# A change to a kernel

A Trainium2 kernel in raw Bass. Each change is traced through the code before it is run; then its result is given, and at the end why.

## The inputs

From the reference program:

~~~python
D_MODEL = 1024
BATCH = 1
SEQ = 512
DEPTH = 1
DEC_BATCH = 8
DEC_SEQ = 4
PAST_LEN = 2048
PAGE_SIZE = 128
POOL_WINDOWS = (2, 4, 8, 16)
N_POOL_GROUPS = len(POOL_WINDOWS)
POOL_GROUP = D_MODEL // 8
POOL_WIDTH = N_POOL_GROUPS * POOL_GROUP
POOL_BUF = max(POOL_WINDOWS) - 1
N_HEADS = 8
N_KV_HEADS = 2
HEAD_DIM = 64
GROUP = N_HEADS // N_KV_HEADS
Q_WIDTH = N_HEADS * HEAD_DIM
KV_WIDTH = N_KV_HEADS * HEAD_DIM
WINDOW = 128
ROPE_THETA = 10000.0
N_BRANCH = 2
IN_WIDTH = POOL_WIDTH + Q_WIDTH + 2 * KV_WIDTH + N_BRANCH * D_MODEL
D_FF = ((8 * D_MODEL // 3 + 127) // 128) * 128
ALPHA = (2.0 * DEPTH) ** 0.25
BETA = (8.0 * DEPTH) ** -0.25
LN_EPS = 1e-5
NEG_INF = -1e30
kernel_name = "hybrid_pool_swa_macaron_deepnorm_step"
_drawn_inputs = setup_inputs
def setup_inputs(seed: int = 0) -> dict:
    key = jax.random.key(seed)
    ks = jax.random.split(key, 32)
    f32 = jnp.float32
    wb = min(WINDOW, PAST_LEN)
    def nrm(k, shape, scale):
        return jax.random.normal(k, shape, f32) * scale
    L = DEPTH
    return {
        "x_prompt": nrm(ks[0], (BATCH, SEQ, D_MODEL), 1.0),
        "x_sample": nrm(ks[1], (DEC_BATCH, DEC_SEQ, D_MODEL), 1.0),
        "cache_pool_u": nrm(ks[2], (L, DEC_BATCH, POOL_BUF, POOL_WIDTH), 1.0),
        "cache_k_win": nrm(ks[3], (L, DEC_BATCH, wb, N_KV_HEADS, HEAD_DIM), 1.0),
        "cache_v_win": nrm(ks[4], (L, DEC_BATCH, wb, N_KV_HEADS, HEAD_DIM), 1.0),
        "w_in": nrm(ks[5], (L, D_MODEL, IN_WIDTH), D_MODEL ** -0.5),
        "pool_w_grp": nrm(ks[6], (L, N_POOL_GROUPS, POOL_GROUP, POOL_GROUP), POOL_GROUP ** -0.5),
        "pool_scale": 1.0 + nrm(ks[7], (L, POOL_WIDTH), 0.1),
        "attn_sinks": nrm(ks[8], (L, N_HEADS), 0.5),
        "w_pool_out": nrm(ks[9], (L, POOL_WIDTH, D_MODEL), POOL_WIDTH ** -0.5),
        "w_attn_out": nrm(ks[10], (L, Q_WIDTH, D_MODEL), Q_WIDTH ** -0.5),
        "w_out": nrm(ks[11], (L, D_MODEL, D_MODEL), BETA * D_MODEL ** -0.5),
        "ffn1_w1": nrm(ks[12], (L, D_MODEL, D_FF), D_MODEL ** -0.5),
        "ffn1_w3": nrm(ks[13], (L, D_MODEL, D_FF), D_MODEL ** -0.5),
        "ffn1_w2": nrm(ks[14], (L, D_FF, D_MODEL), BETA * D_FF ** -0.5),
        "ffn2_w1": nrm(ks[15], (L, D_MODEL, D_FF), D_MODEL ** -0.5),
        "ffn2_w3": nrm(ks[16], (L, D_MODEL, D_FF), D_MODEL ** -0.5),
        "ffn2_w2": nrm(ks[17], (L, D_FF, D_MODEL), BETA * D_FF ** -0.5),
        "ln1_g": 1.0 + nrm(ks[18], (L, D_MODEL), 0.02),
        "ln1_b": nrm(ks[19], (L, D_MODEL), 0.02),
        "ln2_g": 1.0 + nrm(ks[20], (L, D_MODEL), 0.02),
        "ln2_b": nrm(ks[21], (L, D_MODEL), 0.02),
        "ln3_g": 1.0 + nrm(ks[22], (L, D_MODEL), 0.02),
        "ln3_b": nrm(ks[23], (L, D_MODEL), 0.02),
    }
def setup_inputs(seed=0):
    import zlib
    import numpy as np
    out = dict(_drawn_inputs(seed))
    spreads = {}
    factors = {'attn_sinks': 48.981,
     'ln1_g': 2.865,
     'ln1_b': 2.783,
     'ln2_g': 7.78,
     'ln2_b': 16.409,
     'ln3_g': 22.589,
     'ln3_b': 23.235}
    for name, (base, spread) in spreads.items():
        noise = np.random.default_rng([zlib.crc32(name.encode()), seed]).standard_normal(out[name].shape)
        drawn = base * np.exp(spread * noise) if base else spread * noise
        out[name] = __import__('jax').numpy.asarray(drawn.astype(out[name].dtype))
    for name, factor in factors.items():
        out[name] = (out[name] * factor).astype(out[name].dtype)
    return out
~~~

## The kernel

This version passes the check below. Parts that the changes do not touch are left out, as marked.

~~~python
from contextlib import ExitStack
import numpy as np
import concourse.bass as bass
from concourse import mybir
P = 128
D = 1024
KD = D // P
SEQ = 512
DB, DS = 8, 4
NS = DB * DS
T = SEQ + NS
C = T // 2
PAST = 2048
FF = 2816
KF = FF // P // 2
POOLW = 512
WINDOWS = (2, 4, 8, 16)
NG = len(WINDOWS)
BUF = 15
SEG = BUF + DS
LINE = BUF + SEQ + DB * SEG
H, KV, HD = 8, 2, 64
GQ = H // KV
WIN = 128
NBLK = SEQ // WIN
CTXK = DB * WIN
SKEYS = CTXK + NS
QOFF, KOFF = POOLW, POOLW + H * HD
VOFF, GOFF = KOFF + KV * HD, KOFF + 2 * KV * HD
ALPHA = 2.0 ** 0.25
EPS = 1e-5
THETA = 10000.0
NEG = -1e30
SLOTS = 4
RAWS = 4
LAG = 2
UP, DOWN = 2 * KF, KD
MIX1 = 42
FFN_UNITS = 2 * (UP + DOWN)
MIX_BASE = FFN_UNITS
WO_BASE = MIX_BASE + MIX1
FFN2_BASE = WO_BASE + KD
UNITS = FFN2_BASE + FFN_UNITS
F32 = mybir.dt.float32
F32R = mybir.dt.float32r
ALU = mybir.AluOpType
ACT = mybir.ActivationFunctionType
AX = mybir.AxisListType
U_V, U_K, U_Q, U_GA, U_PA, U_GB = 4, 5, 6, 10, 18, 26
TOK_TILES = [(0, 128, 0), (128, 128, 0), (256, 16, 0), (272, 128, 1), (400, 112, 1), (512, 32, 1)]
STAGES = {1: ["poolctx"], 1.5: ["kctx"], 6: ["uout"], 8: ["vkout"], 9: ["grp0"], 10: ["grp1"], 10.5: ["S0"],
          11.5: ["S1"], 13: ["T0"], 14: ["S2"], 14.5: ["PV0"], 15: ["T1"], 16: ["S3"], 16.5: ["PV1"], 17: ["T2"],
          18: ["PV2"], 19: ["Sa"], 20: ["Sb"], 21: ["T3"], 22.5: ["PV3"], 24: ["Ta"], 25: ["Tb"], 27: ["PVs"]}
POOLED_AT = {7: (3, 2), 8: (1, 0)}
EXP_AT = [11, 12, 14.5, 17, 21]
DIVIDE_AT = [12, 13, 15, 18, 23]
GROUPS = {"grp0": (3, 2), "grp1": (1, 0)}
ROUNDS = [name for step in sorted(STAGES) for name in STAGES[step]]
READS = {"poolctx": NG, "kctx": 2, "uout": 2, "grp0": 4, "grp1": 4, "vkout": 4, "Sa": 3, "Sb": 3, "Ta": 3, "Tb": 3,
         "T0": 2, "PVs": 1}
READS |= {f"S{n}": 4 for n in range(NBLK)} | {f"T{n}": 4 for n in range(1, NBLK)} | {f"PV{n}": 1 for n in range(NBLK)}
def freed(name):
    return sum(READS[r] for r in ROUNDS[:ROUNDS.index(name) + 1])
def freed_before(name):
    return freed(name) - READS[name]
def written(name):
    return ROUNDS.index(name) + 1
def is_proj(m):
    return U_PA <= m < U_GB or m >= U_GB and (m - U_GB) % 2 == 1
def program(nc, a, out):
    ctx = ExitStack()
    with ctx:
        def sb(name, shape, dt=F32, where=None):
            return (where or ctx).enter_context(nc.sbuf_tensor(name, shape, dt))
        def sem(name):
            return ctx.enter_context(nc.semaphore(name))
# ... lines 77 to 92 left out
        soft = sb("soft", [P, 2, 6, H])
        fsum = sb("fsum", [P, 2, C])
        stat = sb("stat", [P, 2, C])
        table = sb("table", [P, 3])
# ... lines 97 to 102 left out
        MAX, NEG_MAX, SINK, SUM, DEN, REC = range(6)
# ... lines 104 to 143 left out
        psum = ctx.enter_context(nc.psum_tensor("psum", [P, 8, 512], F32))
# ... lines 145 to 147 left out
        raw_in = [sem(f"raw_in{i}") for i in range(RAWS)]
        vec_in = sem("vec_in")
        vecs_done = sem("vecs_done")
        mixer_in = sem("mixer_in")
        hi_done = sem("hi_done")
        lo_done = sem("lo_done")
        mm_done = [sem(f"mm_done{c}") for c in range(2)]
        evac = [sem(f"evac{c}") for c in range(2)]
        hid_hi_done = [sem(f"hid_hi_done{c}") for c in range(2)]
        hid_done = [sem(f"hid_done{c}") for c in range(2)]
        y_done = [sem(f"y_done{c}") for c in range(2)]
        fsum_done = [sem(f"fsum_done{c}") for c in range(2)]
        shift_mm = [sem(f"shift_mm{c}") for c in range(2)]
        shift_done = [sem(f"shift_done{c}") for c in range(2)]
        dev_done = [sem(f"dev_done{c}") for c in range(2)]
        sq_done = [sem(f"sq_done{c}") for c in range(2)]
        sqsum_done = [sem(f"sqsum_done{c}") for c in range(2)]
        stats_done = [sem(f"stats_done{c}") for c in range(2)]
        var_done = [sem(f"var_done{c}") for c in range(2)]
        std_done = [sem(f"std_done{c}") for c in range(2)]
        center_done = [sem(f"center_done{c}") for c in range(2)]
        rec_done = [sem(f"rec_done{c}") for c in range(2)]
        norm_done = [sem(f"norm_done{c}") for c in range(2)]
        aff_step = sem("aff_step")
        aff_done = [sem(f"aff_done{c}") for c in range(2)]
        act_ready = [sem(f"act_ready{c}") for c in range(2)]
        turn_done = sem("turn_done")
        turn_read = sem("turn_read")
        in_hi_done = sem("in_hi_done")
        v_step = sem("v_step")
        win_step = sem("win_step")
        win_done = sem("win_done")
        q_new_done = sem("q_new_done")
        z_done = sem("z_done")
        poolz_done = sem("poolz_done")
        m_done = [sem(f"m_done{c}") for c in range(2)]
        att_mm = sem("att_mm")
        att_free = sem("att_free")
        neg_done = sem("neg_done")
        exp_done = sem("exp_done")
        prob_done = sem("prob_done")
        yout_done = sem("yout_done")
        yout_v_done = sem("yout_v_done")
        side_stored = sem("side_stored")
        stored = sem("stored")
        block = ctx.enter_context(nc.Block())
        def tok(c):
            return slice(c * C, c * C + C)
        def unit_kind(u):
            for base in (0, FFN2_BASE):
                if base <= u < base + FFN_UNITS:
                    return KD if (u - base) % (UP + DOWN) < UP else KF
            m = u - MIX_BASE
            return NG if m < MIX1 and is_proj(m) else KD
        def bank_of(u, c):
            if MIX_BASE <= u < FFN2_BASE:
                return 2 * c + u % 2
            return 4 * c + u % ring_of(u)
        def ring_of(u):
            return 2 if MIX_BASE - DOWN <= u < FFN2_BASE or u >= UNITS - DOWN else 4
        def stat_bank(l, c):
            return 7 if c else (2, 4, 2)[l]
        def sq_slot(c, o):
            return 4 * c + (o if o < 4 else 1 + (o - 4) % 3)
        def splits(b, s, upto=DOWN + LAG - 2):
            if b + DOWN not in (MIX_BASE, FFN2_BASE, UNITS):
                return [b + s + 2]
            if b + DOWN == UNITS:
                return [b + s + 2] if s + 2 < DOWN else []
            if s < DOWN:
                return [b + s + 2]
            return [] if s == DOWN else [b + DOWN + 2, b + DOWN + 3][:upto - DOWN - LAG + 3]
        SQ_OPS = KD - 2
        def sq_op(l, o):
            return SQ_OPS * l + max(o - 1, 1)
        def y_before(l):
            return (DOWN, 2 * DOWN, 4 * DOWN)[l]
        @block.sync
        def _(sp):
            def w_tiles(w, k0, kn):
                return w[0, k0 * P:(k0 + kn) * P, :].rearrange("(k p) n -> p k n", p=P)
            def load(slot, src, kn, cols):
                first = kn // 2 if kn <= KD else KD
                sp.dma_start(raw[:, slot, 0:first, :], src[:, 0:first, cols]).then_inc(raw_in[slot], 16)
                dst = raw[:, slot, first:kn, :] if kn <= KD else ext_raw[:, slot, :, :]
                sp.dma_start(dst, src[:, first:kn, cols]).then_inc(raw_in[slot], 16)
            def raw_free(u):
                if not isinstance(u, int) or u >= RAWS:
                    sp.wait_ge(lo_done, u - (RAWS - 1))
# ... lines 237 to 302 left out
        def _(pool):
            pool.wait_ge(x_in[-1], 16)
            for i, name in enumerate(("ln1_g", "ln1_b", "ln2_g", "ln2_b", "ln3_g", "ln3_b")):
                pool.dma_start(p0[i * KD:(i + 1) * KD, 0:P], a[name][0].rearrange("(k p) -> k p", p=P)) \
                    .then_inc(vec_in, 16)
            pool.dma_start(p0[6 * KD:VEC_ROWS, 0:P], a["pool_scale"][0].rearrange("(g p) -> g p", p=P)) \
                .then_inc(vec_in, 16)
            loads = [(mean_w[:, :], a["c_mean"]), (band[:, :], a["c_band"]), (smask[:, :], a["c_smask"]),
                     (sinks[:, :], a["attn_sinks"][0:1, :].broadcast_to([P, H]))]
            for j in range(GQ):
                src = a["attn_sinks"][0:1, :].rearrange("a (k j) -> a j k", j=GQ)[:, j, :]
                loads.append((sinks_s[j * NS:(j + 1) * NS, :], src.broadcast_to([NS, KV])))
            assert len(loads) == CONST_DMAS
            for dst, src in loads:
                pool.dma_start(dst, src, allow_slow_non_contiguous=True).then_inc(consts_in, 16)
            def norm_sums(l, c, o):
                if 1 <= o < KD - 1:
                    pool.wait_ge(y_done[c], y_before(l) + o + 1)
                    if o > 1:
                        pool.wait_ge(fsum_done[c], (KD - 2) * l + o - 1)
                    elif l:
                        pool.wait_ge(stats_done[c], l)
                    if o == 2:
                        pool.wait_ge(shift_mm[c], l + 1)
                    first = y[:, 0, tok(c)] if o == 1 else fsum[:, c, :]
                    pool.tensor_tensor(fsum[:, c, :], first, y[:, o, tok(c)], ALU.add).then_inc(fsum_done[c], 1)
                for k in range(1 if o == 3 else o, o + 1) if 3 <= o < KD - 1 else ():
                    pool.wait_ge(sq_done[c], sq_op(l, k))
                    if k > 1:
                        pool.wait_ge(sqsum_done[c], (KD - 2) * l + k - 1)
                    total = sq[:, 4 * c, :]
                    pool.tensor_tensor(total, total, sq[:, sq_slot(c, k), :], ALU.add).then_inc(sqsum_done[c], 1)
            def all_norm_sums(l):
                for s in range(DOWN + LAG):
                    norm_sums(l, 0, s)
                    norm_sums(l, 1, s - LAG)
            pool.wait_ge(mm_done[0], UP)
            for name, src, n in (("k_win_sample", "cache_k_win", WIN), ("v_win_sample", "cache_v_win", WIN),
                                 ("pool_u_sample", "cache_pool_u", BUF)):
                pool.dma_start(out[name][0, :, 0:n - DS], a[src][0, :, DS:n]).then_inc(side_stored, 16)
            all_norm_sums(0)
            pool.wait_ge(mm_done[0], FFN_UNITS)
            pool.wait_ge(mm_done[1], FFN_UNITS)
            pool.memset(line[:, :, 0:BUF], 0.0).then_inc(win_step, 1)
            pool.dma_start(uctx[0:DB * BUF, :], a["cache_pool_u"][0].rearrange("b t w -> (b t) w")) \
                .then_inc(mixer_in, 16)
            for i in range(2):
                pool.dma_start(kctx[i], a["cache_k_win"][0, 4 * i:4 * i + 4].rearrange("b t h d -> t b (h d)")) \
                    .then_inc(mixer_in, 16)
            pool.dma_start(vctx[:, :, :], a["cache_v_win"][0].rearrange("b t h d -> t b (h d)")).then_inc(mixer_in, 16)
            pool.dma_start(inv_cnt[:, :, :], a["c_inv_cnt"]).then_inc(mixer_in, 16)
            pool.dma_start(cos_sin[:, :, :], a["c_cos_sin"]).then_inc(mixer_in, 16)
            pool.dma_start(grp_w[:, :, :], a["pool_w_grp"][0].rearrange("g c d -> c g d")).then_inc(mixer_in, 16)
            pool.wait_ge(att_free, freed("poolctx"))
            steps = 1
            for n, g in enumerate(reversed(range(NG))):
                for c in range(2):
                    pool.wait_ge(evac[c], MIX_BASE + n + 1)
                pool.wait_ge(win_step, steps)
                if n:
                    pool.wait_ge(win_done, n)
                src = line[:, g, :]
                for i in range(g + 1):
                    sh = 1 << i
                    lo = 2 * sh - 1
                    if i:
                        pool.wait_ge(win_step, steps)
                    dst = wins[:, 2 + n if i == g else i % 2, :]
                    ins = pool.tensor_tensor(dst[:, lo:LINE], src[:, lo:LINE], src[:, lo - sh:LINE - sh], ALU.add)
                    ins.then_inc(win_done if i == g else win_step, 1)
                    steps += i < g
                    src = dst
            pool.wait_ge(att_free, freed("uout"))
            pool.dma_start(out["pool_u_prompt"][0, 0], rows_u[0:BUF, 0, :]).then_inc(side_stored, 16)
            for b in range(DB):
                pool.dma_start(out["pool_u_sample"][0, b, BUF - DS:BUF], rows_u[b * DS:(b + 1) * DS, 1, :]) \
                    .then_inc(side_stored, 16)
            pool.wait_ge(att_free, freed("vkout"))
            for name, row in (("k_win_prompt", rows_k[:, 0, :]), ("v_win_prompt", vN[:, NBLK - 1, :])):
                pool.dma_start(out[name][0, 0].rearrange("t h d -> t (h d)"), row).then_inc(side_stored, 16)
            for name, row in (("k_win_sample", rows_k[0:NS, 1, :]), ("v_win_sample", vN[0:NS, NBLK, :])):
                for b in range(DB):
                    pool.dma_start(out[name][0, b, WIN - DS:WIN].rearrange("t h d -> t (h d)"),
                                   row[b * DS:(b + 1) * DS]).then_inc(side_stored, 16)
            all_norm_sums(1)
            all_norm_sums(2)
        @block.scalar
        def _(act):
            def split(u, kn, at=None):
                s, r = (u if at is None else at) % SLOTS, (u if at is None else at) % RAWS
                act.wait_ge(raw_in[r], u * (32 // RAWS) + (32 - r * (32 // RAWS)))
                if at is not None or u >= SLOTS:
                    act.wait_ge(mm_done[1], u - (SLOTS - 1))
                n = min(kn, KD)
                ins = act.activation(ring_hi[:, s, 0:n, :], raw[:, r, 0:n, :], ACT.Copy)
                if kn > KD:
                    ins = act.activation(ext_hi[:, s, :, :], ext_raw[:, r, :, :], ACT.Copy)
                ins.then_inc(hi_done, 1)
            def norm_beside(l, c, o):
                if o == 2:
                    act.wait_ge(shift_mm[c], l + 1)
                    act.activation(stat[:, c, :], psum[:, stat_bank(l, c), 0:C], ACT.Copy, scale=D / (2.0 * P)) \
                        .then_inc(shift_done[c], 1)
                    if c == 0:
                        act.activation(table[:, l:l + 1], mean_w[:, P:P + 1], ACT.Sqrt)
                if o >= 3:
                    for k in (2, 3) if o == 3 else (o,):
                        act.wait_ge(dev_done[c], sq_op(l, k))
                        x = sq[:, 4 * c:4 * c + 3, :] if k == 2 else sq[:, sq_slot(c, k), :]
                        act.activation(x, x, ACT.Square).then_inc(sq_done[c], 1)
            def norm_std(l, c):
                act.wait_ge(var_done[c], l + 1)
                act.activation(stat[:, c, :], stat[:, c, :], ACT.Sqrt, bias=mean_w[:, P:P + 1]) \
                    .then_inc(std_done[c], 1)
            def norm_affine(l, c):
                for i in range(KD // 2):
                    act.wait_ge(norm_done[c], (KD // 2) * l + i + 1)
                    for o in range(2 * i, 2 * i + 2):
                        ins = act.activation(y[:, o, tok(c)], y[:, o, tok(c)], ACT.Identity,
                                             bias=ln_gb[:, 2 * l + 1, o:o + 1], scale=ln_gb[:, 2 * l, o:o + 1])
                        if l < 2:
                            ins.then_inc(aff_step, 1)
                    if l < 2:
                        act.wait_ge(aff_step, KD * (2 * l + c) + 2 * i + 2)
                        ins = act.activation(act_hi[:, 2 * i:2 * i + 2, tok(c)], y[:, 2 * i:2 * i + 2, tok(c)],
                                             ACT.Copy)
                    ins.then_inc(aff_done[c], 1)
            def through(u, c, func, at=None, scale=1.0):
                act.wait_ge(mm_done[c], u + 1)
                act.wait_ge(evac[c], u)
                act.activation(tmp_a[:, c, :], psum[:, bank_of(u if at is None else at, c), 0:C], func, scale=scale) \
                    .then_inc(evac[c], 1)
            def residual(u, c, n, scale):
                if n:
                    act.wait_ge(y_done[c], n)
                through(u, c, ACT.Copy, scale=scale)
            def ffn(l, base, y_n):
                for half in range(2):
                    b = base + half * (UP + DOWN)
                    def up_step(s, u, kn):
                        if s % 2 == 0 and s < UP:
                            through(u, 0, ACT.Silu, at=b + s)
                        if s % 2 == 0 and s >= LAG:
                            through(u - LAG, 1, ACT.Silu, at=b + s - LAG)
                        if kn:
                            split(u + 2, kn, at=b + s + 2)
                    if y_n:
                        act.wait_ge(y_done[0], y_n)
                        act.wait_ge(y_done[1], y_n)
                    if l == 2 and half == 0:
                        norm_std(1, 1)
                    up_step(0, b, 0)
                    if l == 2 and half == 0:
                        norm_affine(1, 1)
                    with act.Fori(0, 4) as i:
# ... lines 458 to 461 left out
                    b += UP
                    if l == 0 and half == 0:
                        act.wait_ge(turn_done, len(TOK_TILES) + 1)
                        act.activation(vecs[:, :], psum[:, VEC_BANK, 0:VEC_ROWS], ACT.Copy).then_inc(vecs_done, 1)
                    for s in range(DOWN + LAG):
                        if s < DOWN:
                            residual(b + s, 0, y_n + s, 0.5)
                            if half == 1:
                                norm_beside(l, 0, s)
                        if half == 1 and s == DOWN:
                            norm_std(l, 0)
                        if s >= LAG:
                            residual(b + s - LAG, 1, y_n + s - LAG, 0.5)
                            if half == 1:
                                norm_beside(l, 1, s - LAG)
                            if half == 1 and s == DOWN + 1:
                                norm_affine(l, 0)
                            for u in splits(b, s, upto=DOWN + LAG - 1):
                                split(u, unit_kind(u))
                    y_n += DOWN
            for i, (t0, n, _) in enumerate(TOK_TILES):
                act.wait_ge(turn_done, i + 1)
                for h in range(2):
                    ins = act.activation(y[:, 4 * h:4 * h + 4, t0:t0 + n],
                                         psum[:, in_bank(i) + h, 0:4 * n].rearrange("p (o t) -> p o t", o=4), ACT.Copy)
                ins.then_inc(turn_read, 1)
                if i in (2, 5):
                    act.wait_ge(turn_read, i + 1)
                    for k in range(KD // 2):
                        pair = slice(2 * k, 2 * k + 2)
                        act.activation(act_hi[:, pair, tok(i // 3)], y[:, pair, tok(i // 3)], ACT.Copy) \
                            .then_inc(in_hi_done, 1)
                        if k == 0:
# ... lines 495 to 499 left out
            def epilogue(m, c):
                u = MIX_BASE + m
                bank = bank_of(u, c)
                if m < U_V:
                    act.wait_ge(mm_done[c], u + 1)
                    act.wait_ge(evac[c], u)
                    n = C if c == 0 else SEQ - C
                    ins = act.activation(line[:, NG - 1 - m, BUF + c * C:BUF + c * C + n], psum[:, bank, 0:n], ACT.Copy)
                    if c == 1:
                        seg = line[:, NG - 1 - m, BUF + SEQ:LINE].rearrange("p (b s) -> p b s", s=SEG)[:, :, BUF:SEG]
                        act.activation(seg, psum[:, bank, n:C].rearrange("p (b s) -> p b s", s=DS), ACT.Copy)
                        ins = act.activation(u_new[:, NG - 1 - m, :], psum[:, bank, n:C], ACT.Copy)
                    ins.then_inc(evac[c], 1)
                elif m == U_V:
                    act.wait_ge(mm_done[c], u + 1)
                    act.wait_ge(evac[c], u)
                    act.activation(vT[:, tok(c)], psum[:, bank, 0:C], ACT.Copy).then_inc(evac[c], 1)
                elif U_GA <= m < U_PA:
                    act.wait_ge(mm_done[c], u + 1)
                    act.wait_ge(evac[c], u)
                    act.activation(m1[:, m - U_GA, tok(c)], psum[:, bank, 0:C], ACT.Sigmoid).then_inc(evac[c], 1)
                elif m >= U_GB and not is_proj(m):
                    through(u, c, ACT.Sigmoid)
            def copy_out(dst, src):
                act.activation(dst, src, ACT.Copy).then_inc(att_free, 1)
            def att_copies(name):
                act.wait_ge(att_mm, written(name))
# ... lines 527 to 542 left out
                elif name in GROUPS:
                    for i, g in enumerate(GROUPS[name]):
                        prod = psum[:, 4 + 2 * i:6 + 2 * i, 0:C]
                        slot = (NG - 1 - g) % 3
                        if g == 0:
                            act.wait_ge(poolz_done, 1)
                        act.activation(scaled[:, slot, :].rearrange("p (c t) -> p c t", c=2), prod, ACT.Copy,
                                       scale=pscale[:, g:g + 1]).then_inc(att_free, 1)
                        act.activation(pz_hi[:, g, :].rearrange("p (c t) -> p c t", c=2), prod, ACT.Copy,
                                       scale=pscale[:, g:g + 1]).then_inc(att_free, 1)
                elif name in ("Ta", "Tb"):
# ... lines 554 to 560 left out
            def exps(i):
                act.wait_ge(neg_done, i + 1)
                st = soft[:, i % 2]
                if i == NBLK:
                    parts = [(p0[:, kv * SKEYS:(kv + 1) * SKEYS], kv) for kv in range(KV)]
                else:
                    pb = (p0, p1)[i % 2][:, 0:H * 2 * WIN].rearrange("p (h k) -> p h k", h=H)
                    parts = [(pb[:, h, (WIN if i == 0 else 0):2 * WIN], h) for h in range(H)]
                for part, h in parts:
                    act.activation(part, part, ACT.Exp, bias=st[:, NEG_MAX, h:h + 1], accum_out=st[:, SUM, h:h + 1])
                act.activation(st[:, SINK, 0:len(parts)], st[:, SINK, 0:len(parts)], ACT.Exp).then_inc(exp_done, 1)
            def beside(at):
                for name in STAGES.get(at, []):
                    if name in ("poolctx", "kctx", "uout", "vkout", *GROUPS) or name[0] == "T":
                        att_copies(name)
                if at in EXP_AT:
                    exps(EXP_AT.index(at))
# ... lines 578 to 604 left out
            for i, (t0, n, c) in enumerate(TOK_TILES):
# ... lines 606 to 608 left out
                for h in range(1 if c else 2):
                    act.activation(xin[0:n, i, 512 * h:512 * h + 512], psum[0:n, out_bank(i) + h, :], ACT.Copy) \
                        .then_inc(yout_done, 1)
        @block.vector
        def _(dve):
            steps = [0]
            def step(ins):
                ins.then_inc(v_step, 1)
                steps[0] += 1
                dve.wait_ge(v_step, steps[0])
            def split(u, kn, at=None):
                s, r = (u if at is None else at) % SLOTS, (u if at is None else at) % RAWS
                dve.wait_ge(hi_done, u + 1)
                n = min(kn, KD)
                ins = dve.tensor_tensor(ring_lo[:, s, 0:n, :], raw[:, r, 0:n, :], ring_hi[:, s, 0:n, :], ALU.subtract)
                if kn > KD:
                    ins = dve.tensor_tensor(ext_lo[:, s, :, :], ext_raw[:, r, :, :], ext_hi[:, s, :, :], ALU.subtract)
                ins.then_inc(lo_done, 1)
            def hidden(u, c, n, f, at):
# ... lines 628 to 633 left out
                dve.wait_ge(evac[c], u + 1)
                hi = hid_hi[:, f, tok(c)] if isinstance(f, int) else hid_hi[:, bass.ds(f, 1), tok(c)]
                lo = hid_lo[:, f, tok(c)] if isinstance(f, int) else hid_lo[:, bass.ds(f, 1), tok(c)]
                v = tmp_v[:, c, :] if isinstance(f, int) else tmp_v[:, c:c + 1, :]
                dve.tensor_copy(hi, v).then_inc(hid_hi_done[c], 1)
                dve.wait_ge(hid_hi_done[c], n + 1)
                dve.tensor_tensor(lo, v, hi, ALU.subtract).then_inc(hid_done[c], 1)
            def residual(u, c, o, factor):
                dve.wait_ge(evac[c], u + 1)
                dve.scalar_tensor_tensor(out=y[:, o, tok(c)], in0=y[:, o, tok(c)], scalar=factor,
                                         in1=tmp_a[:, c, :], op0=ALU.mult, op1=ALU.add).then_inc(y_done[c], 1)
            def deviation(l, c, o):
                if o < 3:
                    return
                for k in (2, 3) if o == 3 else (o,):
                    dve.wait_ge(y_done[c], y_before(l) + k + 1)
                    if k == 2:
                        dve.wait_ge(shift_done[c], l + 1)
                        if l:
                            dve.wait_ge(stats_done[c], l)
                        dve.tensor_tensor(sq[:, 4 * c:4 * c + 3, :], y[:, 0:3, tok(c)],
                                          stat[:, c:c + 1, :].broadcast_to([P, 3, C]), ALU.subtract) \
                            .then_inc(dev_done[c], 1)
                    else:
                        if k > 3:
                            dve.wait_ge(sqsum_done[c], (KD - 2) * l + k - 3)
                        dve.tensor_tensor(sq[:, sq_slot(c, k), :], y[:, k, tok(c)], stat[:, c, :], ALU.subtract) \
                            .then_inc(dev_done[c], 1)
            def norm_center(l, c):
                dve.wait_ge(stats_done[c], l + 1)
                bank = stat_bank(l, c)
                s = stat[:, c, :]
                step(dve.tensor_tensor(s, psum[:, bank, 0:C], s, ALU.subtract))
                step(dve.tensor_tensor(s, s, s, ALU.mult))
                dve.tensor_tensor(s, psum[:, bank ^ 1, 0:C], s, ALU.subtract).then_inc(var_done[c], 1)
                mean = psum[:, bank:bank + 1, 0:C].broadcast_to([P, 4, C])
                for i in range(2):
                    half = y[:, 4 * i:4 * i + 4, tok(c)]
                    ins = dve.tensor_tensor(half, half, mean, ALU.subtract)
                ins.then_inc(center_done[c], 1)
            def norm_reciprocal(l, c):
                dve.wait_ge(std_done[c], l + 1)
                dve.reciprocal(stat[:, c, :], stat[:, c, :]).then_inc(rec_done[c], 1)
            def norm_scale(l, c):
                dve.wait_ge(center_done[c], l + 1)
                dve.wait_ge(rec_done[c], l + 1)
                r = stat[:, c:c + 1, :].broadcast_to([P, 2, C])
                for i in range(KD // 2 + 1):
                    if i < KD // 2:
                        pair = y[:, 2 * i:2 * i + 2, tok(c)]
                        dve.tensor_tensor(pair, pair, r, ALU.mult).then_inc(norm_done[c], 1)
                    if i and l < 2:
                        dve.wait_ge(aff_done[c], (KD // 2) * l + i)
                        pair = slice(2 * i - 2, 2 * i)
                        dve.tensor_tensor(act_lo[:, pair, tok(c)], y[:, pair, tok(c)], act_hi[:, pair, tok(c)],
                                          ALU.subtract).then_inc(act_ready[c], 1)
            def split_act(c):
                for i in range(KD // 2):
                    dve.wait_ge(in_hi_done, KD // 2 * c + i + 1)
                    hi, v = act_hi[:, 2 * i:2 * i + 2, tok(c)], y[:, 2 * i:2 * i + 2, tok(c)]
                    dve.tensor_tensor(act_lo[:, 2 * i:2 * i + 2, tok(c)], v, hi, ALU.subtract).then_inc(act_ready[c], 1)
                    if i == 0:
                        split(3 * c, KD)
            def ffn(l, base, hid_n):
                for half in range(2):
                    b = base + half * (UP + DOWN)
                    def up_step(s, u, n, kn, f=None):
                        f = s // 2 if f is None else f
                        if s % 2 == 1 and s < UP:
                            hidden(u, 0, n, f, b + s)
                        if s % 2 == 1 and s >= LAG:
                            hidden(u - LAG, 1, n - 1, f - 1, b + s - LAG)
                        if kn:
                            split(u + 2, kn, at=b + s + 2)
                    if l == 2 and half == 0:
                        norm_center(1, 1)
                        split(b + 3, KD)
                        norm_reciprocal(1, 1)
# ... lines 712 to 721 left out
                    for s in range(DOWN + LAG):
                        if s < DOWN:
                            residual(b + s, 0, s, 1.0 if half else ALPHA)
                            if half == 1:
                                deviation(l, 0, s)
                        if half == 1 and s == DOWN:
                            norm_center(l, 0)
                        if s >= LAG:
                            residual(b + s - LAG, 1, s - LAG, 1.0 if half else ALPHA)
                            if half == 1:
                                deviation(l, 1, s - LAG)
                            if half == 1 and s == DOWN:
                                norm_reciprocal(l, 0)
                            if half == 1 and s == DOWN + 1:
                                norm_scale(l, 0)
                            for u in splits(b, s):
# ... lines 738 to 743 left out
            def rotate(u, c, dst):
# ... lines 745 to 747 left out
                x = psum[:, bank_of(u, c), 0:C]
                step(dve.tensor_tensor(tmp_v[:, c, :], x, cos_sin[:, 0, tok(c)], ALU.mult))
                half = HD // 2
                for q in range(0, P, half):
                    to = q + half if q % HD == 0 else q - half
                    ins = dve.tensor_tensor(tmp_r[to:to + half], x[q:q + half, :],
                                            cos_sin[q:q + half, 1, tok(c)], ALU.mult)
                step(ins)
                dve.tensor_tensor(dst, tmp_v[:, c, :], tmp_r, ALU.add).then_inc(evac[c], 1)
            def epilogue(m, c):
                u = MIX_BASE + m
                if m == U_K:
                    rotate(u, c, kT[:, tok(c)])
                elif U_Q <= m < U_GA:
                    rotate(u, c, qT[:, m - U_Q, tok(c)])
                    if m == U_GA - 1 and c == 1:
                        dve.wait_ge(evac[1], u + 1)
                        dve.tensor_copy(q_new[:, :].rearrange("p (j t) -> p j t", j=GQ), qT[:, :, SEQ:T]) \
                            .then_inc(q_new_done, 1)
                elif is_proj(m):
# ... lines 768 to 770 left out
                    if m < U_GB:
                        gate = m1[:, m - U_PA, tok(c)]
                        dve.tensor_tensor(gate, prod, gate, ALU.mult) \
                            .then_inc(evac[c], 1)
# ... lines 775 to 779 left out
                    dve.wait_ge(evac[c], u + 1)
                    step(dve.tensor_tensor(tmp_v[:, c, :], tmp_v[:, c, :], m1[:, o, tok(c)], ALU.add))
                    step(dve.tensor_copy(m_hi[:, o, tok(c)], tmp_v[:, c, :]))
                    dve.tensor_tensor(m_lo[:, o, tok(c)], tmp_v[:, c, :], m_hi[:, o, tok(c)], ALU.subtract) \
                        .then_inc(m_done[c], 1)
            def pooled(g):
# ... lines 786 to 793 left out
                head, tail = slice(BUF, BUF + max(WINDOWS)), slice(BUF + max(WINDOWS), LINE)
                step(dve.tensor_tensor(scratch, total[:, head], inv_cnt[:, g, :], ALU.mult))
                dve.tensor_tensor(line[:, g, head], scratch, line[:, g, head], ALU.subtract)
                dve.scalar_tensor_tensor(out=line[:, g, tail], in0=total[:, tail], scalar=1.0 / WINDOWS[g],
                                         in1=line[:, g, tail], op0=ALU.mult, op1=ALU.subtract).then_inc(z_done, 1)
            def grouped(name):
                dve.wait_ge(z_done, NG)
                for i, g in enumerate(GROUPS[name]):
                    dve.wait_ge(att_free, freed_before(name) + 2 * i + 2)
                    dve.tensor_tensor(pz_lo[:, g, :], scaled[:, (NG - 1 - g) % 3, :], pz_hi[:, g, :], ALU.subtract) \
                        .then_inc(poolz_done, 1)
            def scores(name):
                dve.wait_ge(att_mm, written(name))
                if name in ("Sa", "Sb"):
                    i, kv = NBLK, "ab".index(name[1])
                    if kv == 0:
                        dve.wait_ge(att_mm, written("T2"))
                    for n, (bank, k0, kn) in enumerate(((4, 0, 512), (5, 512, 512), (6, CTXK, NS))):
                        dve.scalar_tensor_tensor(out=p0[:, kv * SKEYS + k0:kv * SKEYS + k0 + kn],
                                                 in0=psum[:, bank, 0:kn], scalar=HD ** -0.5,
                                                 in1=smask[:, k0:k0 + kn], op0=ALU.mult, op1=ALU.add) \
                            .then_inc(att_free, 1)
# ... lines 816 to 818 left out
                else:
# ... lines 820 to 824 left out
                    hn, sink = H, sinks
                    mask = band[:, k0:2 * WIN].rearrange("p (a k) -> p a k", a=1).broadcast_to([P, 2, 2 * WIN - k0])
                    for b in range(4):
                        src = psum[:, 4 + b, :].rearrange("p (h k) -> p h k", h=2)[:, :, k0:2 * WIN]
# ... lines 829 to 831 left out
                st = soft[:, i % 2]
                step(dve.tensor_reduce(st[:, MAX, 0:hn], pb, AX.X, ALU.max))
                step(dve.tensor_tensor(st[:, MAX, 0:hn], st[:, MAX, 0:hn], sink[:, 0:hn], ALU.max))
                dve.tensor_scalar(st[:, NEG_MAX, 0:hn], st[:, MAX, 0:hn], -1.0, None, ALU.mult)
                dve.tensor_tensor(st[:, SINK, 0:hn], sink[:, 0:hn], st[:, MAX, 0:hn], ALU.subtract) \
                    .then_inc(neg_done, 1)
            def divide(i):
# ... lines 839 to 842 left out
                else:
                    k0 = WIN if i == 0 else 0
                    pb = (p0, p1)[i % 2][:, 0:H * 2 * WIN].rearrange("p (h k) -> p h k", h=H)[:, :, k0:2 * WIN]
                    hn = H
                step(dve.tensor_tensor(st[:, DEN, 0:hn], st[:, SUM, 0:hn], st[:, SINK, 0:hn], ALU.add))
                step(dve.reciprocal(st[:, REC, 0:hn], st[:, DEN, 0:hn]))
                for h in range(hn):
                    ins = dve.tensor_scalar(pb[:, h, :], pb[:, h, :], st[:, REC, h:h + 1], None, ALU.mult)
                ins.then_inc(prob_done, 1)
            def attended(name):
                dve.wait_ge(att_mm, written(name))
                if name == "PVs":
                    t0, n = SEQ, NS
                else:
                    t0, n = int(name[2]) * WIN, WIN
                o = psum[:, 4, 0:GQ * n].rearrange("p (j t) -> p j t", j=GQ)
                step(dve.tensor_copy(att_hi[:, :, t0:t0 + n], o))
                dve.tensor_tensor(att_lo[:, :, t0:t0 + n], o, att_hi[:, :, t0:t0 + n], ALU.subtract) \
                    .then_inc(att_free, 1)
            def beside(at):
                for name in STAGES.get(at, []):
                    if name in GROUPS:
                        grouped(name)
                    elif name[0] == "S":
                        scores(name)
                    elif name[0:2] == "PV":
                        attended(name)
                for g in POOLED_AT.get(at, ()):
                    pooled(g)
                if at in DIVIDE_AT:
                    divide(DIVIDE_AT.index(at))
# ... lines 874 to 910 left out
        def _(pe):
            def weights(s, k, hi):
                if k < KD:
                    return (ring_hi if hi else ring_lo)[:, s, k, :]
                return (ext_hi if hi else ext_lo)[:, s, k - KD, :]
# ... lines 916 to 930 left out
            def act_wait(l, c):
                return lambda k: pe.wait_ge(act_ready[c], (KD // 2) * l + k // 2 + 1) if k % 2 == 0 else None
            def shift(l, c):
                pe.wait_ge(fsum_done[c], (KD - 2) * l + 1)
                pe.wait_ge(consts_in, 16 * CONST_DMAS)
                pe.matmul(psum[:, stat_bank(l, c), 0:C], mean_w[:, 0:P], fsum[:, c, :], start=True, stop=True) \
                    .then_inc(shift_mm[c], 1)
            def stats(l, c):
                bank = stat_bank(l, c)
                pe.wait_ge(shift_done[c], l + 1)
                pe.wait_ge(fsum_done[c], (KD - 2) * (l + 1))
                pe.matmul(psum[:, bank, 0:C], mean_w[:, 0:P], fsum[:, c, :], start=True, stop=False)
                pe.wait_ge(sqsum_done[c], (KD - 2) * (l + 1))
                pe.matmul(psum[:, bank ^ 1, 0:C], mean_w[:, 0:P], sq[:, 4 * c, :], start=True, stop=False)
                pe.wait_ge(y_done[c], y_before(l) + KD)
                pe.matmul(psum[:, bank, 0:C], mean_w[:, 0:P], y[:, KD - 1, tok(c)], start=False, stop=True)
                pe.wait_ge(sq_done[c], sq_op(l, KD - 1))
                pe.matmul(psum[:, bank ^ 1, 0:C], mean_w[:, 0:P], sq[:, sq_slot(c, KD - 1), :], start=False,
                          stop=True).then_inc(stats_done[c], 1)
            def ffn(l, base, act_l, hid_n):
                for half in range(2):
                    b = base + half * (UP + DOWN)
                    fresh = half == 0
                    def up(s, u, c):
                        ready = act_wait(act_l, c) if isinstance(u, int) and u == base else None
                        part(u, c, KD, act_hi, act_lo, at=s, ready=ready)
                    def up_static(s, c):
                        part(b + s, c, KD, act_hi, act_lo, ready=act_wait(act_l, c) if fresh and s == 0 else None)
                    if l == 2 and half == 0:
                        pe.wait_ge(evac[1], b - 1)
# ... lines 961 to 982 left out
                    def hid_wait(c):
                        return lambda k: pe.wait_ge(hid_done[c], hid_n + k + 1)
# ... lines 985 to 999 left out
            def turn_in(i):
                t0, n, _ = TOK_TILES[i]
                pe.wait_ge(x_in[i], 16)
                if i >= 3:
                    pe.wait_ge(turn_read, i - 2)
                for o in range(KD):
                    ins = pe.transpose(psum[:, in_bank(i) + o // 4, (o % 4) * n:(o % 4 + 1) * n],
                                       xin[0:n, i, o * P:(o + 1) * P], ident[0:n, 0:n])
                ins.then_inc(turn_done, 1)
            def turn_out(i, t0, n, c):
                if c == 0:
                    pe.wait_ge(evac[i // 2], UNITS)
                if i >= 3:
                    pe.wait_ge(yout_done, 2 * (i - 3) + 2)
                for o in range(KD):
                    if o % 2 == 0:
                        pe.wait_ge(aff_done[c], KD + o // 2 + 1)
                    ins = pe.transpose(psum[0:n, out_bank(i) + o // 4, (o % 4) * P:(o % 4 + 1) * P],
                                       y[:, o, t0:t0 + n], ident[:, :])
                ins.then_inc(turn_done, 1)
# ... lines 1020 to 1116 left out
            def mix_part(m, c):
                u = MIX_BASE + m
                if not is_proj(m):
                    part(u, c, KD, act_hi, act_lo, ready=act_wait(1, c) if m == 0 else None)
                elif m < U_GB:
                    if m == U_PA:
                        pe.wait_ge(poolz_done, NG)
                    part(u, c, NG, pz_hi, pz_lo)
                else:
                    if m == U_GB + 1:
                        pe.wait_ge(att_free, freed("PVs" if c else "PV2"))
                    part(u, c, NG, att_hi, att_lo)
            def beside(at):
                for name in STAGES.get(at, []):
                    attend(name)
# ... lines 1132 to 1139 left out
                def m_wait(c):
                    return lambda k: pe.wait_ge(m_done[c], k + 1)
# ... lines 1142 to 1155 left out
VEC_BANK = (UP + 1) % 4
def in_bank(i):
    return 2 + 2 * (i % 3)
def out_bank(i):
    return 2 * (i % 3)
CONST_DMAS = 4 + GQ
MIXER_DMAS = 7
VEC_DMAS = 7
VEC_ROWS = 6 * KD + NG
SIDE_STORES = 3 + 1 + DB + 2 + 2 * DB
def constants():
    f = np.float32
    tok_pos = np.concatenate([np.arange(SEQ), PAST + np.tile(np.arange(DS), DB)]).astype(f)
# ... lines 1169 to 1183 left out
INS = ["x_prompt", "x_sample", "cache_pool_u", "cache_k_win", "cache_v_win", "w_in", "pool_w_grp", "pool_scale",
       "attn_sinks", "w_pool_out", "w_attn_out", "w_out", "ffn1_w1", "ffn1_w3", "ffn1_w2", "ffn2_w1", "ffn2_w3",
       "ffn2_w2", "ln1_g", "ln1_b", "ln2_g", "ln2_b", "ln3_g", "ln3_b"]
OUTS = {"y_prompt": (1, SEQ, D), "y_sample": (DB, DS, D), "pool_u_prompt": (1, 1, BUF, POOLW),
# ... lines 1188 to 1190 left out
def kernel(**inputs):
    import concourse.bacc as bacc
    from concourse.bass_utils import run_bass_kernel_spmd
    nc = bacc.Bacc("TRN2", target_bir_lowering=False, num_devices=1)
    arrays = {name: np.ascontiguousarray(inputs[name]) for name in INS}
    arrays.update(constants())
    a = {name: nc.dram_tensor(f"in_{name}", v.shape, F32, kind="ExternalInput").ap() for name, v in arrays.items()}
    out = {name: nc.dram_tensor(f"out_{name}", shape, F32, kind="ExternalOutput").ap() for name, shape in OUTS.items()}
    program(nc, a, out)
    r = run_bass_kernel_spmd(nc, [{f"in_{name}": v for name, v in arrays.items()}], core_ids=[0])
    return tuple(r.results[0][f"out_{name}"] for name in OUTS)
~~~

## The check

Each version is built for the chip and then run in the instruction-level simulator with its race detector on. The run must end, and the outputs must be finite and agree with the reference within bounds. A version can fail by a data race, a semaphore race, a deadlock, NaN or inf, wrong values, a read of memory that it has not written, or a refusal by the build. The simulator fills memory that was never written with NaN and refuses most reads of bytes that still belong to an earlier tile.

## Change 1, to the kernel above

~~~diff
--- before.py
+++ after.py
@@ -166,6 +166,8 @@
         var_done = [sem(f"var_done{c}") for c in range(2)]
         std_done = [sem(f"std_done{c}") for c in range(2)]
         center_done = [sem(f"center_done{c}") for c in range(2)]
+        center_done_2 = [sem(f"center_done_2{c}") for c in range(2)]
+        mean_done = [sem(f"mean_done{c}") for c in range(2)]
         rec_done = [sem(f"rec_done{c}") for c in range(2)]
         norm_done = [sem(f"norm_done{c}") for c in range(2)]
         aff_step = sem("aff_step")
@@ -321,7 +323,7 @@
                     if o > 1:
                         pool.wait_ge(fsum_done[c], (KD - 2) * l + o - 1)
                     elif l:
-                        pool.wait_ge(stats_done[c], l)
+                        pool.wait_ge(center_done_2[c], (KD // 4) * l)
                     if o == 2:
                         pool.wait_ge(shift_mm[c], l + 1)
                     first = y[:, 0, tok(c)] if o == 1 else fsum[:, c, :]
@@ -332,15 +334,24 @@
                         pool.wait_ge(sqsum_done[c], (KD - 2) * l + k - 1)
                     total = sq[:, 4 * c, :]
                     pool.tensor_tensor(total, total, sq[:, sq_slot(c, k), :], ALU.add).then_inc(sqsum_done[c], 1)
-            def all_norm_sums(l):
+            def norm_center(l, c):
+                pool.wait_ge(mean_done[c], l + 1)
+                for i in range(KD // 4, KD // 2):
+                    pair = y[:, 2 * i:2 * i + 2, tok(c)]
+                    pool.tensor_tensor(pair, pair, fsum[:, c:c + 1, :].broadcast_to([P, 2, C]), ALU.subtract) \
+                        .then_inc(center_done_2[c], 1)
+            def norm(l):
                 for s in range(DOWN + LAG):
                     norm_sums(l, 0, s)
+                    if s == DOWN:
+                        norm_center(l, 0)
                     norm_sums(l, 1, s - LAG)
+                norm_center(l, 1)
             pool.wait_ge(mm_done[0], UP)
             for name, src, n in (("k_win_sample", "cache_k_win", WIN), ("v_win_sample", "cache_v_win", WIN),
                                  ("pool_u_sample", "cache_pool_u", BUF)):
                 pool.dma_start(out[name][0, :, 0:n - DS], a[src][0, :, DS:n]).then_inc(side_stored, 16)
-            all_norm_sums(0)
+            norm(0)
             pool.wait_ge(mm_done[0], FFN_UNITS)
             pool.wait_ge(mm_done[1], FFN_UNITS)
             pool.memset(line[:, :, 0:BUF], 0.0).then_inc(win_step, 1)
@@ -384,8 +395,8 @@
                 for b in range(DB):
                     pool.dma_start(out[name][0, b, WIN - DS:WIN].rearrange("t h d -> t (h d)"),
                                    row[b * DS:(b + 1) * DS]).then_inc(side_stored, 16)
-            all_norm_sums(1)
-            all_norm_sums(2)
+            norm(1)
+            norm(2)
         @block.scalar
         def _(act):
             def split(u, kn, at=None):
@@ -411,6 +422,8 @@
                         x = sq[:, 4 * c:4 * c + 3, :] if k == 2 else sq[:, sq_slot(c, k), :]
                         act.activation(x, x, ACT.Square).then_inc(sq_done[c], 1)
             def norm_std(l, c):
+                act.wait_ge(stats_done[c], l + 1)
+                act.activation(fsum[:, c, :], psum[:, stat_bank(l, c), 0:C], ACT.Copy).then_inc(mean_done[c], 1)
                 act.wait_ge(var_done[c], l + 1)
                 act.activation(stat[:, c, :], stat[:, c, :], ACT.Sqrt, bias=mean_w[:, P:P + 1]) \
                     .then_inc(std_done[c], 1)
@@ -666,11 +679,9 @@
                 step(dve.tensor_tensor(s, psum[:, bank, 0:C], s, ALU.subtract))
                 step(dve.tensor_tensor(s, s, s, ALU.mult))
                 dve.tensor_tensor(s, psum[:, bank ^ 1, 0:C], s, ALU.subtract).then_inc(var_done[c], 1)
-                mean = psum[:, bank:bank + 1, 0:C].broadcast_to([P, 4, C])
-                for i in range(2):
-                    half = y[:, 4 * i:4 * i + 4, tok(c)]
-                    ins = dve.tensor_tensor(half, half, mean, ALU.subtract)
-                ins.then_inc(center_done[c], 1)
+                half = y[:, 0:KD // 2, tok(c)]
+                dve.tensor_tensor(half, half, psum[:, bank:bank + 1, 0:C].broadcast_to([P, KD // 2, C]),
+                                  ALU.subtract).then_inc(center_done[c], 1)
             def norm_reciprocal(l, c):
                 dve.wait_ge(std_done[c], l + 1)
                 dve.reciprocal(stat[:, c, :], stat[:, c, :]).then_inc(rec_done[c], 1)
@@ -680,6 +691,8 @@
                 r = stat[:, c:c + 1, :].broadcast_to([P, 2, C])
                 for i in range(KD // 2 + 1):
                     if i < KD // 2:
+                        if i >= KD // 4:
+                            dve.wait_ge(center_done_2[c], (KD // 4) * l + i - KD // 4 + 1)
                         pair = y[:, 2 * i:2 * i + 2, tok(c)]
                         dve.tensor_tensor(pair, pair, r, ALU.mult).then_inc(norm_done[c], 1)
                     if i and l < 2:
~~~

### Trace

1. Hunks in order.
- Semaphores: adds `center_done_2[c]` and `mean_done[c]`.
- Pool `norm_sums`, o == 1, l > 0: the wait `stats_done[c] >= l` becomes `center_done_2[c] >= 2*l`; it guards the write of `fsum[:, c, :]`.
- Pool: new `norm_center` subtracts `fsum[:, c]` from `y[:, 4:8, tok(c)]` in two pairs; `all_norm_sums` becomes `norm`, with `norm_center(l, 0)` at s == 8 and `norm_center(l, 1)` at the end.
- Two call-site hunks rename the calls.
- ScalarE `norm_std`: waits `stats_done`, copies PSUM bank `stat_bank(l, c)` into `fsum[:, c, :]`, increments `mean_done`.
- VectorE `norm_center`: subtracts the PSUM mean from `y[:, 0:4]` only.
- VectorE `norm_scale`: waits `center_done_2` before pairs 2 and 3.

2. Constants. KD = 8, KD//4 = 2, KD//2 = 4, C = 272, DOWN = 8, LAG = 2. `stat_bank` gives 2, 4, 2 for c = 0 and 7 for c = 1. The mean squared deviation from the shift sits in `bank ^ 1`: 3, 5, 3 and 6.

3. Operands. Pool reads `y` and `fsum`, both SBUF, so no GpSimd operand is in PSUM. The shapes are [128, 2, 272] on both inputs, with a zero step in a later dimension that stays inside the partition. The ScalarE copy is [128, 272] fp32 from PSUM into SBUF, which that engine may do. No memory is added. Two more lists make four semaphores. The printed declarations come to well under 100, against 256 per core; the declarations in lines 145 to 147 are left out.

4. Is the `center_done_2` count right? Pool runs i = 2, 3, one increment each, so the value after layer l is 2(l+1). `norm_scale` waits `2*l + i - 2 + 1`: 1 and 2 for l = 0, 3 and 4 for l = 1, 5 and 6 for l = 2. Pair i = 2 is `y[:, 4:6]` and pair i = 3 is `y[:, 6:8]` on both engines. Each semaphore has one incrementing engine, and the counts agree. `mean_done[c]` rises once per `norm_std` call and Pool waits `l + 1`; the same call already feeds `std_done[c] >= l + 1`.

5. Is `fsum` free when ScalarE overwrites it? Pool's last write (o = 6) brings `fsum_done` to 6(l+1), and `stats` has `pe.wait_ge(fsum_done[c], (KD - 2) * (l + 1))`. TensorE reads `fsum` in the first matmul of `stats`; the fourth carries `.then_inc(stats_done[c], 1)`. The Trainium skill, page "PSUM — Partial Sum Buffer", states that matmuls start and complete in program order. So `act.wait_ge(stats_done[c], l + 1)` covers both accesses.

6. Does the replaced wait lose anything? For l = 1, o = 1, Pool rewrites `fsum` after `center_done_2 >= 2`. That value follows both Pool reads of the mean. Those follow `mean_done >= 1`, which follows `stats_done >= 1`. The old guarantee is contained in the new one.

7. Is `y[:, 4:8]` ready for Pool's write? Its writers are the residuals, covered by `pe.wait_ge(y_done[c], y_before(l) + KD)` inside `stats`. Its readers are Pool's own sums (o = 4 to 6, covered by `fsum_done`), the matmul on `y[:, KD - 1]`, and `deviation` for k = 4 to 7. The `deviation` reads reach `stats_done` through `dev_done`, `sq_done` and `sqsum_done`. All of them precede `mean_done`. VectorE's centering touches `y[:, 0:4]`, disjoint bytes.

8. Deadlock on Pool, c = 0, s = 8? Pool blocks on `mean_done[0]` before `norm_sums(l, 1, 6)`. `mean_done[0]` needs `stats(l, 0)`, which needs the c = 0 sums, all issued by s = 6, and `sq_done[0]` for o = 7 from ScalarE at s = 7. ScalarE reaches `norm_std(l, 0)` at s = 8. Earlier, `deviation(l, 1, 5)` at s = 7 waits `sqsum_done[1] >= 6l + 2`, issued by Pool at its s = 5. For c = 1, l = 1, Pool waits for `norm_std(1, 1)` at the head of `ffn(2)`, before `norm(2)` is needed. The position of `stats` in the TensorE loop and the other `norm_std(l, 1)` calls are left out; the printed lines show no cycle.

9. The new ScalarE instruction and what runs beside it. For l = 0, c = 0:
- ScalarE: `act.wait_ge(stats_done[c], l + 1)`, then a read of `psum[:, 2, 0:272]` on all 128 partitions.
- VectorE: `dve.wait_ge(stats_done[c], l + 1)`, then `dve.tensor_tensor(s, psum[:, bank, 0:C], s, ALU.subtract)`, a read of the same `psum[:, 2, 0:272]`.

Both engines are at s == DOWN and are released by one increment of one semaphore. Before the change, `norm_std` began with `var_done` and touched only `stat`, so bank 2 had one reader in this window.

10. Does any wait separate the two reads? VectorE's previous waits, in `residual` and `deviation` at s = 8, cover ScalarE work up to s = 7. VectorE never waits on `mean_done`. ScalarE's `act.wait_ge(var_done[c], l + 1)` stands after the copy, not before it. ScalarE's earlier `y_done` and `dev_done` waits cover VectorE instructions issued before `norm_center`. The first VectorE wait that implies the copy has finished is `std_done` in `norm_reciprocal`, after all of `norm_center`. So the copy is unordered with two VectorE reads of bank 2: the first subtraction and the broadcast centering read.

11. Is a read beside a read a conflict? The same PSUM page says that two different engines on one bank and quadrant at once raise the collision error, a ScalarE read with a VectorE read included, and that colliding readers mostly get wrong data. Both reads span all four quadrants of bank 2. The older ScalarE read of this bank, in `norm_beside` at o == 2, is kept apart by `shift_done`, which `stats` and `deviation` both wait on. The new read has no such edge. The pair recurs on bank 4 (l = 1), bank 2 (l = 2) and bank 7 (c = 1).

12. Later TensorE writes of the stat bank. For c = 0, each reuse goes through an `act_ready`, `aff_done` or `evac` wait downstream of ScalarE instructions that follow the copy; `std_done` comes from the next activation. The waits in `part` are left out, so this point is not settled further, and it would be met after step 10's pair.

13. Values. Bank `stat_bank` holds the mean of all eight chunks after `stop=True`; the copy has no scale, so Pool subtracts the same numbers VectorE did. The variance path does not read `fsum` after `stats`. With clean reads the arithmetic is unchanged.

14. Weighing. Counts, `fsum` reuse, `y` ordering and legality close on printed lines; for progress, the printed lines show no cycle. The one open fault is the missing order between ScalarE's copy and VectorE's reads of the same PSUM bank. It is absent on every schedule and first met in layer 0, c = 0, bank 2. The forecast is a PSUM bank conflict reported as a data race. The remaining doubt is whether the detector counts two reads of one bank as a conflict; the Trainium skill does not say how the simulator treats them, and without that report the version would likely pass.

Verdict before the run: it fails with a data race (chance of passing: 27 in 100).

### Result

The version failed with a data race.

~~~text
PsumBankConflict: PSUM bank conflict (core 0): DVE READ(psum) and the earlier Activation READ(psum) both use PSUM bank 2, partitions 0-31, and nothing orders them: the earlier instruction is Activation instruction #187 and engine DVE is only synchronized with Activation instructions through #186.
Prior Instruction I-1497 : ACT Activation wait:S[stats_done0]>=1 out=[dt.float32@fsum_set:[[544, 128], [1, 272]]] in=[dt.float32@psum_set+1024:[[4096, 128], [1, 272]], 0, 1, 0] func=ActivationFunctionType.Copy  update:S[mean_done0]++1
Current Instruction I-3044 : DVE TensorTensor wait:S[stats_done0]>=1 out=[dt.float32@stat_set:[[544, 128], [1, 272]]] in=[dt.float32@psum_set+1024:[[4096, 128], [1, 272]], dt.float32@stat_set:[[544, 128], [1, 272]]] op=AluOpType.subtract  update:S[v_step]++1
~~~

## Trying a fix

Steps 9 and 10 found this: Activation I-1497 is the `mean_done` copy of bank 2, and DVE I-3044 is the first subtraction in `norm_center`. A repair must order every VectorE read after the copy, so VectorE's opening wait should be on `mean_done[c]`.

~~~diff
--- before.py
+++ after.py
@@ -674,5 +674,5 @@
                             .then_inc(dev_done[c], 1)
             def norm_center(l, c):
-                dve.wait_ge(stats_done[c], l + 1)
+                dve.wait_ge(mean_done[c], l + 1)
                 bank = stat_bank(l, c)
                 s = stat[:, c, :]
~~~

The copy increments `mean_done[c]` after its own wait on `stats_done[c]`, so the new wait keeps the old guarantee and puts both VectorE reads of the bank behind the copy, for either c and all three layers. The new risk is a cycle: ScalarE must reach `norm_std` without needing VectorE work behind `norm_center`. The printed calls satisfy that; the left-out calls likely do. Later TensorE reuse of the bank stays behind VectorE. A pass is likely. Chance of passing: 87 in 100.

The patched version passed the check.

The run confirms that the new wait closes the bank conflict and leaves no deadlock; the patched version was not run on a chip. It cures the fault and keeps Pool's share of the centering. Given up is `norm_center` starting beside the copy. "A repair must order every VectorE read after the copy" is too strong: a copy held behind `center_done[c]` would also be ordered. The forecast guessed at left-out calls and at TensorE's reuse.

## Why change 1 failed

The rule comes from the Trainium skill, page "PSUM — Partial Sum Buffer": two engines may not use one bank and quadrant at once, reads against reads included. The check applies the same rule.

VectorE's reads of the mean also stand in the kernel before the change. There ScalarE's one printed read of what a norm puts in the statistics bank, in `norm_beside`, was ordered ahead by `shift_done`, on which `stats` waits.

A chip would be harmed whenever the reads overlap: that page gives status 1004 and mostly wrong read data (not run).

The trace in hindsight. Steps 9 to 11 decided it, and the run settles step 14's doubt about two reads.

False:
- Step 1, "Two call-site hunks": one; `norm(0)` lies in the Pool hunk.
- Step 9, "touched only `stat`": the Sqrt also reads `mean_w` as bias.
- Step 10, "`residual` and `deviation` at s = 8": `norm_center` comes first at s = 8, so the previous waits are those of s = 7.
- Step 10, "first VectorE wait … is `std_done`": `residual`'s `evac[1]` wait at s = 8 comes earlier, still after `norm_center`.

Steps 8 and 12 rested on left-out lines; the patched version's pass showed no deadlock or race there. The failing run stopped at bank 2, so it did not show the recurrence on banks 4 and 7. No second fault appeared.

To carry over. When a change adds an access to a PSUM bank, read or write, list the other engines' accesses to the same quadrants of that bank and find the waits that order each pair. Waits of two engines on the same producer's semaphore do not order the two engines with each other, and two reads can collide too.
